# A change to a kernel

A Trainium2 kernel in raw Bass. Each change is traced through the code before it is run; then its result is given, and at the end why.

## The inputs

From the reference program:

~~~python
D_MODEL = 1024
BATCH = 1
SEQ = 256
DEPTH = 2
MEM_LEN = 256
N_EVEN = (DEPTH + 1) // 2
N_ODD = DEPTH // 2
MIX_WIDTH = D_MODEL
A_WIDTH = MIX_WIDTH // 2
A_CONV = 3
B_WIDTH = MIX_WIDTH - A_WIDTH
POOL_WINDOWS = (2, 4, 8, 16)
B_GROUP = B_WIDTH // len(POOL_WINDOWS)
IN_COLS = 3 * A_WIDTH + B_WIDTH
C_CONV = 31
XATTN_HEADS = 4
XATTN_HEAD_DIM = D_MODEL // XATTN_HEADS
D_FF = ((8 * D_MODEL // 3 + 255) // 256) * 256
N_EXPERTS = 8
TOP_K = 2
D_FF_EXPERT = 7 * D_MODEL // 2
EPS = 1e-6
HEAD_DIM = 64
ROPE_DIM = HEAD_DIM // 4
ROPE_THETA = 500000.0
NORM_EPS = 1e-6
NEG_INF = -1e30
FORCE_SCORE = 1e6
MOBA_HEADS = D_MODEL // (2 * HEAD_DIM)
MOBA_BLOCK = 256
MOBA_TOPK = 3
MOBA_QCHUNK = 32
DIFF_HEADS = D_MODEL // (4 * HEAD_DIM)
DIFF_VDIM = 2 * HEAD_DIM
DIFF_QCHUNK = 128
MOBA_W = MOBA_HEADS * HEAD_DIM
DIFF_QK_W = DIFF_HEADS * 2 * HEAD_DIM
DIFF_V_W = DIFF_HEADS * DIFF_VDIM
EVEN_IN = 3 * MOBA_W + 2 * DIFF_QK_W + DIFF_V_W
EVEN_MIX = MOBA_W + DIFF_V_W
def setup_inputs(seed=0):
    out = dict(first_inputs(seed))
    for name, value in second_inputs(seed + 1).items():
        if name != "x":
            out[name + "_2"] = value
    return out
def setup_inputs(seed=0):
    import zlib
    import numpy as np
    out = dict(_drawn_inputs(seed))
    spreads = {}
    factors = {'ev_pool_scale': 3.487,
     'od_ln_g': 2.895,
     'od_ln_b': 3.144,
     'xa_norm': 8.0,
     'xa_norm_mem': 3.671,
     'norm1_g_2': 8.0,
     'norm2_g_2': 4.464,
     'final_g_2': 8.281,
     'ev_lambda_2': 8.0,
     'ev_subln_g_2': 8.0,
     'od_cmp_pos_2': 5.312,
     'od_cmp_b1_2': 52.304,
     'od_cmp_b2_2': 64.0,
     'moe_bg_2': 8.0,
     'moe_be_2': 8.0}
    for name, (base, spread) in spreads.items():
        noise = np.random.default_rng([zlib.crc32(name.encode()), seed]).standard_normal(out[name].shape)
        drawn = base * np.exp(spread * noise) if base else spread * noise
        out[name] = jnp.asarray(drawn.astype(out[name].dtype))
    for name, factor in factors.items():
        out[name] = (out[name] * factor).astype(out[name].dtype)
    return out
~~~

## The kernel

This version passes the check below. Parts that the changes do not touch are left out, as marked.

~~~python
from contextlib import ExitStack
import concourse.bass as bass
import numpy as np
from concourse import mybir
F32 = mybir.dt.float32
I32 = mybir.dt.int32
BF16 = mybir.dt.bfloat16
ALU = mybir.AluOpType
ACT = mybir.ActivationFunctionType
AX = mybir.AxisListType
P = 128
T = 256
TC = T // P
D = 1024
KD = D // P
# ... lines 16 to 25 left out
HD = 64
MOBA_H, DIFF_H, NSA_H, NSA_KV = 8, 4, 16, 4
# ... lines 28 to 39 left out
    at = 0
# ... lines 41 to 50 left out
HP, QP = P // 2, P // 4
# ... lines 52 to 66 left out
        at, n = CONST[name]
# ... lines 68 to 140 left out
        self.b, self.n, self.freed, self.before = b, n, freed, before
class Block:
    def __init__(self, slot, landed, loads):
        self.slot, self.landed, self.loads = slot, landed, loads
        self.release = None
# ... lines 146 to 149 left out
def stacked_blocks_kernel(nc, A, consts_dram, counts_dram, slots_dram, out):
    with ExitStack() as ctx:
        def sb(name, shape, dt=F32):
            return ctx.enter_context(nc.sbuf_tensor(name, shape, dt))[:]
# ... lines 154 to 157 left out
        xn = sb("xn", [P, KD, T])
# ... lines 159 to 162 left out
        sq = sb("sq", [P, KD, T])
        att = sb("att", [P, 12 * T])
        rstd = sb("rstd", [P, T])
        const = sb("const", [P, NCONST])
        cols = sb("cols", [P, ROW_TILES * P])
        ones = sb("ones", [P, P])
        mean_of = sb("mean_of", [P, P])
        roots = sb("roots", [P, 3, 2 * DIFF_H])
# ... lines 171 to 176 stand in the diff
        cmp_w2 = sb("cmp_w2", [P, 2, CMP_F // P, HD])
        rowbias = sb("rowbias", [1, 2, EG + E2])
        b2v = sb("b2v", [1, HD])
        lamrow = sb("lamrow", [1, 4, HD])
        lam = sb("lam", [P, 8])
        cs = sb("cs", [P, KD])
        mod = sb("mod", [P, 2, 6, KD])
        scol = sb("scol", [P, 2, 2, KD])
# ... lines 185 to 218 left out
        PBUF = 4
# ... lines 220 to 271 left out
        g_ith = kT[:, 7, 24:24 + EG * EG].rearrange("p (i g) -> p i g", i=EG)
        g_prod = kT[:, 7, 176:176 + TC * EG * EG].rearrange("p (c i g) -> p c i g", c=TC, i=EG)
# ... lines 274 to 279 stand in the diff
            home = sq.rearrange("p k t -> p (k t)") if a.in_sq else att
            return home[:, a.i % 2 * WBLK:(a.i % 2 + 1) * WBLK]
        mixed = xn
        PSB = [ctx.enter_context(nc.psum_tensor(f"bank{b}", [P, 512], F32))[:] for b in range(8)]
# ... lines 284 to 291 left out
        no_bits, late_mask, early_mask = zeros[:, 0:P], zeros[:, 0:2 * P], zeros[:, P:2 * P]
# ... lines 293 to 295 left out
        bank_full = [sem(f"bank_full{b}") for b in range(8)]
# ... lines 297 to 309 left out
        h_ready = sem("h_ready")
        sq_ready = sem("sq_ready")
        var_ready = sem("var_ready")
        sum_ready = sem("sum_ready")
        scaled_ready = sem("scaled_ready")
        std_ready = sem("std_ready")
        root_ready = sem("root_ready")
# ... lines 317 to 331 left out
        raw_ready = sem("raw_ready")
        evened = sem("evened")
# ... lines 334 to 390 left out
        def fill(b, freed=None):
            bank_n[b] += 1
            if freed is None:
                free_n[b] += 1
                freed = (bank_free[b], free_n[b])
            last_fill[b] = Fill(b, bank_n[b], freed, last_fill[b])
            return last_fill[b]
        turn_at = [0]
        IDLE_BANK = 7
        def fill_turn(freed=None):
            turn_at[0] = (turn_at[0] + 1) % 4
            return fill(turn_at[0], freed)
        def count(sem, n):
            at = tally.get(sem.name, 0)
            tally[sem.name] = at + n
            return at
        def counted(sem):
            return tally.get(sem.name, 0)
# ... lines 409 to 427 left out
        def kblk(b):
            return slot_data(b).rearrange("p (k n) -> p k n", k=KD)
        def rblk(b):
            return slot_data(b).rearrange("p (k n) -> p k n", n=D)
        def col_load(W, at, n=WBLK, to=0):
            src = W[:, at:at + n].rearrange("(k p) n -> p k n", p=P)
            return lambda b: (kblk(b)[:, :, to:to + n], src)
        def row_load(W, at, n=WBLK, to=0):
# ... lines 436 to 463 left out
        def linear(W, c0, n, done, beside=None, starts=None):
# ... lines 465 to 476 left out
        def token_linear(W, c0, n, done, beside=None):
# ... lines 478 to 489 left out
        def root_of(st, freed, bank=None):
            st.var, st.std, st.root = count(var_ready, 1), count(std_ready, 1), count(root_ready, 1)
            st.fill = fill_turn(freed) if bank is None else fill(bank, freed)
            st.idle = last_fill[IDLE_BANK]
        def sum_of(st):
            st.sum, st.spread, st.added = count(sum_ready, 1), count(spread_ready, 1), 0
        def norm(h_at, to_xn=True, shifted=False, freed=None, bank=None):
            st = Stage()
            st.h, st.raw = h_at, None
            st.sq = count(sq_ready, 4)
            st.xn = count(xn_ready, KD) if to_xn else None
            st.scaled = count(scaled_ready, KD) if shifted else None
            if freed is None:
                freed = (scaled_ready, st.scaled + KD) if shifted else (xn_ready, st.xn + KD)
            root_of(st, freed, bank)
            sum_of(st)
            return st
        def raw_norm(h_at, raw):
            even = count(evened, 2)
            st = norm(h_at, freed=(evened, even + 2))
            st.even, st.raw, st.raws = even, raw, count(raw_ready, 4)
            return st
        def column_norm(h_at, raw, bank=None):
            st = Stage()
            st.h, st.sq, st.xn, st.scaled = h_at, count(sq_ready, 4), None, None
            root_of(st, (var_ready, counted(var_ready) + 1), bank)
# ... lines 516 to 521 stand in the diff
            st = Stage()
            st.width = T
            n_steps = -(-n_hidden // HSTEP)
            st.steps = []
            st.sg, st.used = counted(sg_ready), counted(hid_used)
# ... lines 527 to 571 left out
        def wide_steps(gate_up, down, paired, placed, after_first):
# ... lines 573 to 575 left out
            for d in range(N1 // 2 + 1):
                x = Stage()
                x.up_part = count(up_parted, 1) if d == N1 // 2 and not paired else None
                banks = ROUND_BANKS[d % 2]
# ... lines 580 to 615 left out
        ROUND_BANKS, RESULT_BANKS = ((0, 1, 2), (3, 6, 7)), (4, 5)
# ... lines 617 to 642 left out
        def maps(units, turned_at, begun=False, pairs=None):
# ... lines 644 to 714 left out
        ffn.units = [f for x in ffn.steps for f in x.units]
# ... lines 716 to 719 left out
        pw1.units = []
        for i in range(4):
            b = block(col_load(A["od_pw1_w"][0], i * T, T), col_load(A["od_pw1_w"][0], D + i * T, T, T))
            fs = [fill_turn((glu_ready, 2 * i + 2)), fill_turn((sg_ready, count(sg_ready, 2) + 2))]
# ... lines 724 to 728 left out
        conv.sq, conv.scaled = count(sq_ready, 4), None
# ... lines 730 to 738 left out
        route1.fill = fill_turn()
# ... lines 740 to 794 left out
        moe1[-1].h = counted(h_ready)
        moe1[-1].out = result_fills()
        moe1_last = len(blocks)
        slots_open[0] = SLOTS
        twin = Stage()
# ... lines 800 to 806 stand in the diff
            st = Stage()
            st.l = l
            st.norm = norm(h_at, shifted=True)
# ... lines 810 to 885 left out
            prev.h = counted(h_ready)
            prev.out = four_fills(h_ready)
            count(sg_ready, sum(2 if x.paired else 4 for x in st.groups))
            assert ada_made[0] == 2 * ADA_BLOCKS and not ada_left
            st.blocks_end = len(blocks)
            st.h = counted(h_ready)
# ... lines 892 to 899 stand in the diff
        MW = MOBA_H * HD
        units = []
        for n in range(4):
# ... lines 903 to 908 left out
            for s in range(2):
                for m in range(TC):
                    for half in range(2):
                        if n < 2:
                            hd = 2 * (2 * n + s) + half
                            u.values.append((2 * half + s, m, slice(half * HD, (half + 1) * HD), s * T,
                                             vtok[:, m, hd * HD:(hd + 1) * HD], m == 0, m == TC - 1))
                        else:
                            hd = 2 * (n - 2) + s
                            u.values.append((2 * half + s, m, slice(0, P), s * T,
                                             vtok[:, m, MW + hd * P:MW + (hd + 1) * P],
                                             m == 0 and half == 0, m == TC - 1 and half == 1))
# ... lines 921 to 927 stand in the diff
        ev2.va = token_linear(W2, 2 * MW, MW, proj_ready)
        ev2.att.score_fills(units[0], (6, 7))
        ev2.att.score_fills(units[1], (6, 7))
        ev2.vb = token_linear(W2, 5 * MW, MW, proj_ready)
# ... lines 932 to 935 left out
        ev2.sq, ev2.sub = count(sq_ready, 2), count(mix_ready, 2)
        ev2.heads = Stage()
        root_of(ev2.heads, (root_ready, counted(root_ready) + 1))
        ev2.spread = [fill_turn((mix_ready, ev2.sub + i + 1)) for i in range(2)]
        ev2.out = linear(A["ev_w_out_2"][0], 0, D, h_ready)
# ... lines 941 to 947 stand in the diff
        b.release = (bank_full[fs[1].b], fs[1].n)
        od2.kc, od2.vc = Stage(), Stage()
# ... lines 950 to 955 stand in the diff
            b = block(col_load(W3, QW + 2 * KW * (1 + i)))
            st.done = counted(proj_ready)
# ... lines 958 to 960 left out
            b.release = (bank_full[st.vu[-1][2].b], st.vu[-1][2].n)
            od2.kv.append(st)
        od2.gate_fill = fill_turn((gates_ready, 1))
        od2.q = linear(W3, 0, QW, proj_ready)
        for st in od2.kv:
            st.dup = counted(dup_ready)
            st.dup_fills = [fill(6 + g, (dup_ready, count(dup_ready, 1) + 1)) for g in range(2)]
        od2.q.rots = [fill(4 + i % 2) for i in range(4)]
        od2.q.rope = count(rope_ready, 4)
        od2.blk = count(blk_ready, 2)
        od2.cmp = []
# ... lines 972 to 985 left out
        for i, st in enumerate(od2.cmp):
            st.hid = count(cmp_ready, 2)
            st.hfill = fill_turn((cmp_ready, st.hid + 2))
        units = []
# ... lines 990 to 1004 left out
        od2.att = maps(units, (att, z[:, 8:14, :].rearrange("p k t -> p (k t)")), begun=True, pairs=SCORE_PAIRS)
        od2.att.score_fills(units[0], SCORE_PAIRS[0])
        for i, st in enumerate(od2.cmp):
            st.out = count(cmp_ready, 2)
            st.ofill = fill_turn((cmp_ready, st.out + 2))
        od2.csoft = count(csoft_ready, 4)
        od2.by_block = fill(5, (blockwise_ready, 1))
        od2.att.score_fills(units[1], SCORE_PAIRS[1])
        od2.cscore = fill(5, (csoft_ready, od2.csoft + 1))
        od2.att.rest(lambda: fill(TURN_BANKS[1], (csoft_ready, od2.csoft + 4)))
        od2.out = linear(A["od_w_out_2"][0], 0, D, h_ready)
# ... lines 1016 to 1053 left out
        def _(sp):
            def released(b):
                if b.release is not None:
                    sp.wait_ge(*b.release)
# ... lines 1058 to 1100 left out
            for st in moe2:
                group = None
                for i in range(at, st.blocks_end):
                    if i == moe1_last + 1:
                        sp.wait_ge(spread_ready, twin.spread + 1)
                    if i == moe2[0].blocks_end + 2:
                        sp.wait_ge(spread_ready, od2.norm.spread + 1)
# ... lines 1108 to 1140 left out
        def _(pool):
            nc.gpsimd.memset(ones[:], 1.0).then_inc(ones_set, 1)
            nc.gpsimd.memset(no_bits, 0.0).then_inc(ones_set, 1)
# ... lines 1144 to 1149 left out
        def _(pe):
            def open_bank(f):
                if f.before is not None:
                    pe.wait_ge(*f.before.freed)
                return PSB[f.b]
            def landed(b):
                pe.wait_ge(slot_landed[b.slot], b.landed)
            def unit(b, u, f, x, ready=None, middle=None):
                ps = open_bank(f)
                for c in range(2):
                    if c and middle is not None:
                        middle()
                    for k in range(KD):
                        if ready is not None and c == 0:
                            ready(k)
                        mm = nc.tensor.matmul(ps[:, c * T:(c + 1) * T],
# ... lines 1166 to 1171 stand in the diff
            def raws(st):
                return lambda k: pe.wait_ge(raw_ready, st.raws + k // 2 + 1)
            def raw_unit(st, i, b, u, f):
                if i == 0:
                    unit(b, u, f, st.raw, raws(st), lambda: pe_mean_squares(st, 0))
                    spread_root(st)
# ... lines 1178 to 1187 left out
            def pe_linear(st, x, ready):
                for i, (b, u, f) in enumerate(st.units):
                    if u == 0:
                        landed(b)
                    unit(b, u, f, x, ready if i == 0 else None)
                    sums_beside(st, i)
# ... lines 1194 to 1207 left out
            def normed(st):
                return lambda k: pe.wait_ge(xn_ready, st.xn + k + 1)
            def means(f, x, n, ready):
                ps = open_bank(f)
                for k in range(n):
                    if k == n - 2:
                        busy(conv.idle, 22)
                    pe.wait_ge(ready, k + 1)
                    mm = nc.tensor.matmul(ps[:, 0:T], mean_of[:], x[:, k, :], start=k == 0, stop=k == n - 1)
                mm.then_inc(bank_full[f.b], 1)
            def busy(idle, n):
                if idle is not None:
                    pe.wait_ge(*idle.freed)
                for _ in range(n):
                    nc.tensor.matmul(PSB[IDLE_BANK], no_bits, zero_row, start=True, stop=True)
            def spread_roots(to, first, done=spread_ready):
                for i in range(to.shape[1] // P):
                    mm = nc.tensor.transpose(to[:, i * P:(i + 1) * P], roots[:, 1, first + i:first + i + 1].to_broadcast([P, P]),
                                             ident)
                mm.then_inc(done, 1)
            def pe_mean_squares(st, n=10):
                if n:
                    busy(st.idle, n)
                pe.wait_ge(sum_ready, st.sum + 1)
                ps = open_bank(st.fill)
                for c in range(TC):
                    for j in range(2):
                        mm = nc.tensor.matmul(ps[:, c:c + 1], sq[:, j, c * P:(c + 1) * P], mean_of[:, 0:1],
                                              start=j == 0, stop=j == 1)
                mm.then_inc(bank_full[st.fill.b], 1)
            def spread_root(st):
                pe.wait_ge(root_ready, st.root + 1)
                spread_roots(PSB[st.fill.b][:, T:2 * T], 0)
# ... lines 1241 to 1243 left out
            def pe_norm(st, n=10):
                pe_mean_squares(st, n)
                pe_roots(st)
                busy(st.idle, 4 if st.scaled is not None else 2)
# ... lines 1248 to 1290 left out
            def pe_maps(st):
                units = st.units
                def scores(u):
# ... lines 1294 to 1303 left out
                    def late_rows(half, s):
                        q, k = u.score[half] if u.joint else u.score[s][half]
                        to = late[half] if u.joint else late[half][:, s * T:(s + 1) * T]
# ... lines 1307 to 1365 left out
            def pe_memory_kv(st, of=None):
                def ready(k):
                    pe.wait_ge(memn_ready, st.memn + k + 1)
# ... lines 1369 to 1388 left out
            def gate_up(x, of=None):
                landed(x.gate)
                landed(x.up)
                for j, f in enumerate(x.units):
                    ps = open_bank(f)
                    src = xn if of is None or j >= 2 else of.raw
                    ready = None if of is None else {0: raws(of), 2: normed(of)}.get(j)
# ... lines 1396 to 1417 left out
            def last_down(st):
# ... lines 1419 to 1422 left out
                for m in range(KD):
                    f = st.y[m // 2]
                    for j in range(x.n):
                        mm = nc.tensor.matmul(PSB[f.b][:, m % 2 * T:(m % 2 + 1) * T], rblk(x.down)[:, j, m * P:(m + 1) * P],
                                              hid[:, (st.n_steps - 1) % 2, j, :], start=False, stop=False,
                                              skip_group_check=True)
# ... lines 1429 to 1647 left out
            def open_y(st):
                pe.wait_ge(ones_set, 3)
                for f in st.y:
                    nc.tensor.matmul(open_bank(f), no_bits, zero_row, start=True, stop=False,
                                     skip_group_check=True)
            def close_y(st):
                for f in st.y:
                    nc.tensor.matmul(PSB[f.b], no_bits, zero_row, start=False, stop=True,
                                     skip_group_check=True).then_inc(bank_full[f.b], 1)
# ... lines 1657 to 1806 left out
            def pe_more():
                pe.wait_ge(excess_ready, 1)
                with pe.If(pe.value_load(order[0:1, E1:E1 + 1], min_val=0, max_val=T) > CAPS[0]):
                    for f in moe1[-1].out:
                        pe.wait_ge(*f.freed)
                    nc.tensor.matmul(PSB[0], no_bits, zero_row, start=True, stop=True).then_inc(more_down, 1)
                    for m, (rank, at, w) in enumerate(MORE):
# ... lines 1814 to 1819 left out
                        for half in range(2):
                            nc.tensor.matmul(PSB[4 + half], no_bits, zero_row, start=True, stop=False,
                                             skip_group_check=True)
# ... lines 1823 to 1841 left out
                        for half in range(2):
                            nc.tensor.matmul(PSB[4 + half], no_bits, zero_row, start=False, stop=True,
                                             skip_group_check=True).then_inc(more_full, 1)
# ... lines 1845 to 1920 left out
            pe_linear(pw2, mixed, lambda k: pe.wait_ge(mix_ready, conv.mix + k + 1))
# ... lines 1922 to 1930 left out
            for st in moe1:
# ... lines 1932 to 1942 left out
                for d, x in enumerate(st.doubles):
                    def middle():
                        if d:
                            for c in st.doubles[d - 1].c:
                                turn_chunk(c)
                        elif st.i:
                            scatter_slots(moe1[st.i - 1], st.i)
                        if d == 2:
                            place_slots(st)
# ... lines 1952 to 1956 left out
                if st.i + 1 < E1:
                    gather_tokens(moe1[st.i + 1])
# ... lines 1959 to 1980 stand in the diff
            pe.wait_ge(lam_ready, 1)
            ps = open_bank(ev2.lam_fill)
            nc.tensor.matmul(ps[:, 0:2], ones[0:1, :], lam[0:1, 6:8], start=True, stop=True)\
                .then_inc(bank_full[ev2.lam_fill.b], 1)
            pe_linear(r[3], xn, None)
# ... lines 1986 to 1999 left out
            for i in range(DIFF_H):
                pe.wait_ge(sq_ready, ev2.sq + i // 2 + 1)
                for c in range(TC):
                    mm = nc.tensor.matmul(ps[:, TC * i + c:TC * i + c + 1], sq[:, i, c * P:(c + 1) * P], mean_of[:, 0:1],
                                          start=True, stop=True)
            mm.then_inc(bank_full[f.b], 1)
            pe.wait_ge(root_ready, ev2.heads.root + 1)
            for i, f in enumerate(ev2.spread):
# ... lines 2008 to 2021 stand in the diff
                    rotate(od2.kc, 8)
            ps = open_bank(od2.gate_fill)
# ... lines 2024 to 2115 left out
            pe_linear(od2.out, mixed, lambda k: pe.wait_ge(mix_ready, od2.att.mix + k + 1))
# ... lines 2117 to 2126 left out
        def _(act):
            def full(f):
                act.wait_ge(bank_full[f.b], f.n)
                return PSB[f.b]
            def squares(st, x):
                for u in range(4):
                    act.wait_ge(h_ready, st.h - 3 + u)
                    nc.scalar.activation(sq[:, 2 * u:2 * u + 2, :], x[:, 2 * u:2 * u + 2, :], ACT.Square)\
                        .then_inc(sq_ready, 1)
            def root(st, n=TC):
                act.wait_ge(var_ready, st.var + 1)
                nc.scalar.activation(roots[:, 1, 0:n], roots[:, 0, 0:n], ACT.Sqrt).then_inc(std_ready, 1)
            def shift_rows(st, shift):
                for k in range(KD):
                    act.wait_ge(scaled_ready, st.scaled + k + 1)
                    nc.scalar.activation(xn[:, k, :], xn[:, k, :], ACT.Identity, bias=shift(k)).then_inc(xn_ready, 1)
            def copy_unit(st, dst, i, scale=None, of=None):
                b, u, f = st.units[i]
                d = dst(i)
                if of is not None and i < 2:
                    act.wait_ge(evened, of.even + i + 1)
                ps = full(f)[:, 0:2 * T]
                if len(d.shape) == 3:
                    ps = ps.rearrange("p (c t) -> p c t", c=2)
                if scale is None:
# ... lines 2152 to 2157 stand in the diff
            def pairs(x, at_chunk=0):
                return lambda i: x[:, at_chunk + 2 * i:at_chunk + 2 * i + 2, :]
            def tokens(c0=0):
                return lambda i: vtok[:, i % TC, c0 + i // TC * WBLK:c0 + (i // TC + 1) * WBLK]
            def act_attention(st, q_unit):
                def exps(j):
                    act.wait_ge(score_ready, st.score + j.i + 1)
                    p = p_att[:, j.i % PBUF]
                    for c in range(TC):
                        ins = nc.scalar.activation(p[:, c, 0:j.W], p[:, c, 0:j.W], ACT.Exp,
                                                   bias=mx[:, j.i % PBUF, c:c + 1], accum_out=den[:, j.i % PBUF, c:c + 1])
# ... lines 2169 to 2198 left out
            def act_maps(st):
                units = st.units
                def exps(u):
                    for half, f in enumerate(u.late_fill):
                        act.wait_ge(score_ready, st.score + 3 * u.i + half + 1)
                        for s in range(2):
                            at = 4 + 2 * half + s
                            ins = nc.scalar.activation(u.late[half][:, s, :], PSB[f.b][:, s * T:(s + 1) * T], ACT.Exp,
                                                       bias=u.less[:, at:at + 1], accum_out=u.mass[:, at:at + 1])
# ... lines 2208 to 2241 left out
            def act_gates(units, first=0, last=None, w=T, of=None):
                for i in range(first, len(units) if last is None else last):
                    if of is not None and i < 2:
                        act.wait_ge(evened, of.even + i + 1)
# ... lines 2246 to 2261 left out
            def silu(to, r, rows_, *tiles):
                for t in tiles:
                    act.wait_ge(*r.tile[t])
                nc.scalar.activation(to, PSB[r.fill.b][rows_, :], ACT.Silu).then_inc(sg_ready, 1)
# ... lines 2266 to 2304 left out
            def act_tokens_by_row(fills, of=None):
                for i, f in enumerate(fills):
                    to = xn_tok[:, i // 2, i % 2 * 512:(i % 2 + 1) * 512]
# ... lines 2308 to 2312 left out
                    else:
                        act.wait_ge(root_ready, of.root + 1)
                        nc.scalar.activation(to, full(f), ACT.Copy, scale=roots[:, 1, i // 2:i // 2 + 1]).then_inc(xtok_ready, 1)
# ... lines 2316 to 2431 left out
            for i in range(4):
# ... lines 2433 to 2436 left out
                else:
                    act.wait_ge(evened, norm_od.even + 2)
                for c in range(2):
                    nc.scalar.activation(sg[:, c, :], PSB[f.b][:, c * T:(c + 1) * T], ACT.Sigmoid,
                                         bias=col("od_pw1_b", KD + 2 * i + c)).then_inc(sg_ready, 1)
            act_memory_kv(kv1)
            for u in range(4):
                act.wait_ge(centred, u + 1)
                nc.scalar.activation(sq[:, 2 * u:2 * u + 2, :], conv_y[:, 2 * u:2 * u + 2, :], ACT.Square)\
                    .then_inc(sq_ready, 1)
# ... lines 2447 to 2488 left out
            squares(twin, h)
            root(twin, 2 * TC)
            shift_rows(twin, lambda k: mod[:, 0, 0, k:k + 1])
# ... lines 2492 to 2498 stand in the diff
            exps, rest = act_maps(ev2.att)
            copy_unit(ev2.va, tokens(), 0)
# ... lines 2501 to 2503 left out
            copy_units(ev2.vb, tokens(MW))
            rest()
            for u in range(2):
                act.wait_ge(mix_ready, ev2.att.mix + 2 + u + 1)
                nc.scalar.activation(sq[:, 2 * u:2 * u + 2, :], mixed[:, 4 + 2 * u:6 + 2 * u, :], ACT.Square)\
                    .then_inc(sq_ready, 1)
            root(ev2.heads, 2 * DIFF_H)
            act_experts(moe2[0])
# ... lines 2512 to 2519 stand in the diff
                    .then_inc(proj_ready, 1)
                for b, c, f in st.vu:
# ... lines 2522 to 2533 left out
            for i, st in enumerate(od2.cmp):
                ps = full(st.hfill)
                for fc in range(CMP_F // P):
                    src, bias = ps[:, 2 * fc * QP:2 * (fc + 1) * QP], col("od_cmp_b1_2", 2 * i + fc)
# ... lines 2538 to 2546 left out
            for i, st in enumerate(od2.cmp):
                ps = full(st.ofill)
                if i == 0:
                    for hb in range(2):
                        half = slice(hb * HD, (hb + 1) * HD)
                        nc.scalar.activation(kcmp[half, :, :, hb, :].rearrange("p c o n -> p o c n"),
                                             ps[half, 0:2 * QP].rearrange("p (o c n) -> p o c n", o=2, c=2),
                                             ACT.Identity, bias=col("cmp_b2k", 0)[half]).then_inc(cmp_ready, 1)
                else:
                    for e in range(2):
                        nc.scalar.activation(vcmp[:, :, e, :], ps[:, 0:2 * HD].rearrange("p (c d) -> p c d", c=2),
                                             ACT.Identity, scale=con("rowhalf")[:, e:e + 1]).then_inc(cmp_ready, 1)
# ... lines 2559 to 2571 left out
            act.wait_ge(root_ready, final2.root + 1)
            for half in range(2):
                nc.scalar.activation(x_tok[:, 0, half * 512:(half + 1) * 512], full(out_fills[2 * half]), ACT.Copy,
                                     scale=roots[:, 1, 0:1]).then_inc(rows_out[0], 1)
# ... lines 2576 to 2579 left out
        def _(dve):
# ... lines 2581 to 2587 left out
            def chain(ins):
                after(step(ins))
            def full(f):
                dve.wait_ge(bank_full[f.b], f.n)
                return PSB[f.b]
# ... lines 2593 to 2600 left out
            def mend_root(st, n):
# ... lines 2602 to 2606 left out
                nc.vector.scalar_tensor_tensor(y, a, 1.5, y, ALU.add, ALU.mult).then_inc(root_ready, 1)
# ... lines 2608 to 2611 left out
            def add_squares(st, upto=3):
                while st.added < upto:
                    st.added += 1
                    j = st.added
                    dve.wait_ge(sq_ready, st.sq + j + 1)
# ... lines 2617 to 2621 left out
            def raw_pair(st, g, i):
                dve.wait_ge(h_ready, st.h - 3 + i)
                for k in (2 * i, 2 * i + 1):
                    ins = nc.vector.tensor_scalar(st.raw[:, k, :], h[:, k, :], g(k), None, ALU.mult)
                ins.then_inc(raw_ready, 1)
            def squares_behind(st, i):
                if st is None:
                    return
                if st.raw is not None:
# ... lines 2631 to 2636 stand in the diff
            def normalise_raw(st, first):
                add_squares(st)
                root = root_rows(st)
                chain(nc.vector.tensor_copy(rstd, root))
                even(first)
                dve.wait_ge(raw_ready, st.raws + 4)
                for u in range(4):
# ... lines 2644 to 2650 stand in the diff
                else:
                    add_squares(st)
                    root = root_rows(st)
                if given is not None:
                    dve.wait_ge(*given)
                dve.wait_ge(h_ready, st.h)
# ... lines 2657 to 2662 stand in the diff
            def steps_beside(steps):
                for x in steps:
                    if x is not None:
                        ada_step(x)
            def add_units(st, then=None):
                for i, (b, u, f) in enumerate(st.units):
# ... lines 2669 to 2671 left out
                    nc.vector.tensor_tensor(hp, full(f).rearrange("p (c t) -> p c t", c=2), hp, ALU.add)\
                        .then_inc(h_ready, 1)
                    squares_behind(then, i)
            def add_chunks(fills, s, op0, op1=ALU.add, then=None):
                for i, f in enumerate(fills):
# ... lines 2677 to 2681 left out
                    ins.then_inc(h_ready, 1)
                    squares_behind(then, i)
            def add_sums(fills, then):
                for i, f in enumerate(fills):
                    hp = h[:, 2 * i:2 * i + 2, :]
                    nc.vector.tensor_tensor(hp, full(f).rearrange("p (c t) -> p c t", c=2), hp, ALU.add)\
                        .then_inc(h_ready, 1)
# ... lines 2689 to 2799 left out
            def paired_product(st, s):
                x = st.steps[s]
                to = token_buffer(x)
# ... lines 2803 to 2817 left out
            def triple_first(st, x, weights=None):
                c0 = x.c[0]
                to = token_buffer(c0)
# ... lines 2821 to 2834 left out
            def triple_third(st, x, weights=None):
                c1 = x.c[1]
                to = token_buffer(c1)
# ... lines 2838 to 2840 left out
                tile_product(to[0:HP, :], c1, x.three, slice(HP, P), 2, 3, weights=weights).then_inc(c1.made[0], 1)
# ... lines 2842 to 2857 left out
            def add_scattered(st):
                dve.wait_ge(h_ready, st.h)
                for i, f in enumerate(st.out):
                    hp = h[:, 2 * i:2 * i + 2, :]
                    nc.vector.tensor_tensor(hp, full(f).rearrange("p (c t) -> p c t", c=2), hp, ALU.add)\
                        .then_inc(h_ready, 1)
            def ada_columns(adas):
                for a in adas:
                    l, b = a.i // ADA_BLOCKS, a.i % ADA_BLOCKS
                    c0 = b * (WBLK // P)
                    to = mod[:, l].rearrange("p m k -> p (m k)")[:, c0:c0 + 4]
# ... lines 2869 to 3021 left out
            def dve_experts(st):
# ... lines 3023 to 3036 left out
                def paired_group_product(x, i):
                    c = x.c[i]
                    to, ps = token_buffer(c), full(c.pair.fill)
# ... lines 3040 to 3074 left out
            def dve_excess(st):
# ... lines 3076 to 3078 left out
                with dve.If(dve.value_load(most2[0:1, l:l + 1], min_val=0, max_val=T) > GROUP_CAP):
                    dve.wait_ge(h_ready, st.h)
# ... lines 3081 to 3115 left out
            def dve_more():
                PER = 4 + HC * N1 + 2 + 4
                dve.wait_ge(excess_ready, 1)
                dve.wait_ge(h_ready, twin.h)
# ... lines 3120 to 3134 left out
            def turned_tokens(i, f):
                nc.vector.tensor_copy((h, memT)[i // 4][:, 2 * (i % 4):2 * (i % 4) + 2, :],
                                      full(f).rearrange("p (c t) -> p c t", c=2)).then_inc(h_ready, 1)
# ... lines 3138 to 3165 left out
            root = PSB[norm_mem.fill.b][:, T:2 * T]
            for u in range(4):
                mp = memT[:, 2 * u:2 * u + 2, :]
                nc.vector.tensor_tensor(mp, mp, twice(root), ALU.mult).then_inc(mem_scaled, 1)
# ... lines 3170 to 3242 left out
            root = root_rows(conv)
# ... lines 3244 to 3257 left out
            for st in moe1:
# ... lines 3259 to 3275 left out
                            after_it = moe1[st.i + 1]
                            take_slots(after_it.rank, after_it.width).then_inc(gather_ready, 1)
                if not st.paired:
# ... lines 3279 to 3284 stand in the diff
            nc.vector.scalar_tensor_tensor(v12, v1, EPS, ps[:, 1, :], ALU.mult, ALU.add).then_inc(var_ready, 1)
            mend_root(twin, 2 * TC)
            dve.wait_ge(spread_ready, twin.spread + 1)
            dve.wait_ge(h_ready, twin.h)
# ... lines 3289 to 3294 stand in the diff
                                                     ALU.mult, ALU.mult)
                if k % 2:
                    ins.then_inc(h_ready, 1)
            prod = sq[0:1, 0, 0:2 * HD].rearrange("p (i d) -> p i d", i=2)
# ... lines 3299 to 3322 left out
            for i, f in enumerate(ev2.spread):
                y = mixed[:, 4 + 2 * i:6 + 2 * i, :]
                nc.vector.scalar_tensor_tensor(y, y, subg, full(f).rearrange("p (c t) -> p c t", c=2), ALU.mult, ALU.mult)\
                    .then_inc(mix_ready, 1)
# ... lines 3327 to 3333 stand in the diff
            for i, pos in enumerate(("pos_k", "pos_v")):
                if i:
                    dve.wait_ge(proj_ready, od2.vc.done + 1)
# ... lines 3337 to 3381 left out
            dve.wait_ge(root_ready, final2.root + 1)
# ... lines 3383 to 3411 left out
~~~

## The check

Each version is built for the chip and then run in the instruction-level simulator with its race detector on. The run must end, and the outputs must be finite and agree with the reference within bounds. A version can fail by a data race, a semaphore race, a deadlock, NaN or inf, wrong values, a read of memory that it has not written, or a refusal by the build. The simulator fills memory that was never written with NaN and refuses most reads of bytes that still belong to an earlier tile.

## Change 1, to the kernel above

~~~diff
--- before.py
+++ after.py
@@ -171,6 +171,7 @@
         twin_mean = sb("twin_mean", [P, KD, 2])
         twin_scale = sb("twin_scale", [P, KD])
         zeros = sb("zeros", [P, 512], BF16)
+        shift_out = sb("shift_out", [P, 2, 2])
         router1 = sb("router1", [P, KD, E1])
         router2 = sb("router2", [P, 2, KD, EG + E2])
         gate_w = sb("gate_w", [P, KD, 3 * NSA_H])
@@ -274,6 +275,7 @@
         g_order, g_load = kT[:, 7, 232:232 + EG], kT[:, 7, 236:236 + EG]
         comb_by = kT[:, 7, 224:224 + TC * EPG].rearrange("p (c n) -> p c n", c=TC)
         order_f = kT[:, 7, 128:128 + E1 + 1]
+        raw_shifted = att[:, 0:KD * (T + 2)].rearrange("p (k t) -> p k t", k=KD)
         def flat(i, g, n):
             return rt[:, i].rearrange("p c n -> p (c n)")[:, 0:g * n].rearrange("p (g n) -> p g n", g=g)
         def ada_acc(a):
@@ -516,6 +518,11 @@
             st.sum, st.added = count(sum_ready, 1), 0
             st.raw, st.raws = raw, count(raw_ready, 4)
             return st
+        def raw_units(st, units, banks):
+            st.raw_units = [(b, u, [f, fill(bank, f.freed)]) for (b, u, f), bank in zip(units, banks)]
+            b, u, fills = st.raw_units[-1]
+            b.release = (bank_full[fills[1].b], fills[1].n)
+            st.raws, st.even = count(raw_ready, 4), count(evened, 2)
         N1 = E1_FF // HSTEP
         chunks = []
         def ffn_steps(n_hidden, gate_up, down, ada_at=(), after_first=None):
@@ -800,7 +807,7 @@
         twin.h = counted(h_ready)
         twin.sq, twin.xn, twin.scaled = count(sq_ready, 4), count(xn_ready, KD), count(scaled_ready, KD)
         twin.spread = count(spread_ready, 1)
-        root_of(twin, (scaled_ready, twin.scaled + KD))
+        root_of(twin, (evened, counted(evened) + 2))
         twin.again = fill_turn((h_ready, twin.h + 4))
         count(h_ready, 4)
         def experts(l, h_at):
@@ -892,8 +899,10 @@
             return st
         W2 = A["ev_w_in_2"][0]
         ev2 = Stage()
-        def rope_linear(W, c0, n):
+        def rope_linear(W, c0, n, raw=None):
             st = linear(W, c0, n, proj_ready)
+            if raw is not None:
+                raw_units(raw, st.units, (4, 5))
             st.rots = [fill(4 + i % 4) for i in range(len(st.units))]
             st.rope = count(rope_ready, len(st.units))
             return st
@@ -921,7 +930,8 @@
             u.scaler = None if n < 2 else "lambda"
             u.evac = (slice(0, 2 * T), mixed[:, 2 * n:2 * n + 2, :])
             units.append(u)
-        ev2.ropes = [rope_linear(W2, at * MW, MW) for at in (0, 1, 3)]
+        ev2.ropes = [rope_linear(W2, 0, MW, twin)]
+        ev2.ropes += [rope_linear(W2, at * MW, MW) for at in (1, 3)]
         ev2.lam_fill = fill_turn()
         ev2.ropes.append(rope_linear(W2, 4 * MW, MW))
         ev2.att = maps(units, (att, kT.rearrange("p k t -> p (k t)")), begun=True)
@@ -941,7 +951,7 @@
         moe2 = [experts(0, ev2.out.end)]
         W3 = A["od_w_in_2"][0]
         od2 = Stage()
-        od2.norm = norm(moe2[0].h, shifted=True)
+        od2.norm = norm(moe2[0].h, shifted=True, freed=(evened, counted(evened) + 2))
         QW, KW = NSA_H * HD, NSA_KV * HD
         b = block(col_load(W3, QW))
         fs = [fill_turn((proj_ready, count(proj_ready, 1) + 1)) for _ in range(2)]
@@ -950,6 +960,7 @@
         od2.kc.units, od2.vc.units = [(b, 0, fs[0])], [(b, 1, fs[1])]
         od2.kc.rots, od2.kc.rope = [fill(4)], count(rope_ready, 1)
         od2.kc.done, od2.vc.done = fs[0].freed[1] - 1, fs[1].freed[1] - 1
+        raw_units(od2.norm, [(b, 0, fs[0]), (b, 1, fs[1])], (5, 6))
         od2.kv = []
         for i in range(2):
             st = Stage()
@@ -1166,6 +1177,18 @@
                                               kblk(b)[:, k, u * T + c * P:u * T + (c + 1) * P], x[:, k, :],
                                               start=k == 0, stop=k == KD - 1)
                 mm.then_inc(bank_full[f.b], 1)
+            def shifted_unit(st, i, ready=None, middle=None):
+                b, u, fills = st.raw_units[i]
+                for c, f in enumerate(fills):
+                    if c and middle is not None:
+                        middle()
+                    ps = open_bank(f)
+                    for k in range(KD):
+                        if ready is not None and c == 0:
+                            ready(k)
+                        mm = nc.tensor.matmul(ps[:, 0:T + 2], kblk(b)[:, k, u * T + c * P:u * T + (c + 1) * P],
+                                              raw_shifted[:, k, :], start=k == 0, stop=k == KD - 1)
+                    mm.then_inc(bank_full[f.b], 1)
             def sums_beside(st, i):
                 if st.beside[i] is not None:
                     ada_sums(st.beside[i].ada)
@@ -1959,22 +1982,25 @@
                 down_chunk(x.c[0])
             scatter_slots(moe1[-1], E1)
             pe_more()
-            ps = open_bank(twin.fill)
-            nc.tensor.matmul(ps[:, 0:2 * TC], no_bits, no_bits[:, 0:2 * TC], start=True, stop=False, skip_group_check=True)
-            for k in range(KD):
-                if k % 2 == 0:
-                    pe.wait_ge(sq_ready, twin.sq + k // 2 + 1)
-                for c in range(TC):
-                    mm = nc.tensor.matmul(ps[:, 2 * c:2 * c + 2], sq[:, k, c * P:(c + 1) * P], twin_mean[:, k, :],
-                                          start=False, stop=k == KD - 1, skip_group_check=True)
-            mm.then_inc(bank_full[twin.fill.b], 1)
-            busy(twin.idle, 5)
-            pe.wait_ge(root_ready, twin.root + 1)
-            spread_roots(ps[:, T:2 * T], 2)
-            spread_roots(open_bank(twin.again)[:, 0:T], 0, bank_full[twin.again.b])
+            def twin_means():
+                ps = open_bank(twin.fill)
+                nc.tensor.matmul(ps[:, 0:2 * TC], no_bits, no_bits[:, 0:2 * TC], start=True, stop=False, skip_group_check=True)
+                for k in range(KD):
+                    if k % 2 == 0:
+                        pe.wait_ge(sq_ready, twin.sq + k // 2 + 1)
+                    for c in range(TC):
+                        mm = nc.tensor.matmul(ps[:, 2 * c:2 * c + 2], sq[:, k, c * P:(c + 1) * P], twin_mean[:, k, :],
+                                              start=False, stop=k == KD - 1, skip_group_check=True)
+                mm.then_inc(bank_full[twin.fill.b], 1)
+            def twin_spread():
+                pe.wait_ge(root_ready, twin.root + 1)
+                spread_roots(PSB[twin.fill.b][:, T:2 * T], 2)
+                spread_roots(open_bank(twin.again)[:, 0:T], 0, bank_full[twin.again.b])
             r = ev2.ropes
-            pe_linear(r[0], xn, normed(twin))
-            pe_linear(r[1], xn, None)
+            landed(r[0].units[0][0])
+            shifted_unit(twin, 0, raws(twin), twin_means)
+            shifted_unit(twin, 1, None, twin_spread)
+            pe_linear(r[1], xn, normed(twin))
             rotate(r[0], 0)
             pe_linear(r[2], xn, None)
             rotate(r[1], 4)
@@ -2008,14 +2034,13 @@
                 spread_roots(open_bank(f), 4 * i, bank_full[f.b])
             pe_linear(ev2.out, mixed, lambda k: pe.wait_ge(mix_ready, ev2.sub + k // 2 - 1) if k in (4, 6) else None)
             pe_experts(moe2[0])
-            pe_norm(od2.norm)
             landed(od2.kc.units[0][0])
-            unit(*od2.kc.units[0], xn, normed(od2.norm))
-            unit(*od2.vc.units[0], xn)
+            shifted_unit(od2.norm, 0, raws(od2.norm), lambda: pe_mean_squares(od2.norm, 0))
+            shifted_unit(od2.norm, 1, None, lambda: spread_root(od2.norm))
             for i, st in enumerate(od2.kv):
                 b, u, f = st.ku
                 landed(b)
-                unit(b, u, f, xn)
+                unit(b, u, f, xn, normed(od2.norm) if i == 0 else None)
                 for b, c, f in st.vu:
                     token_unit(b, c, f, xn, KW, KW)
                 if i == 0:
@@ -2152,6 +2177,13 @@
                     nc.scalar.copy(d, ps).then_inc(f.freed[0], 1)
                 else:
                     nc.scalar.activation(d, ps, ACT.Copy, scale=scale).then_inc(f.freed[0], 1)
+            def copy_shifted(st, to, scale=1.0):
+                for i, (b, u, fills) in enumerate(st.raw_units):
+                    act.wait_ge(evened, st.even + i + 1)
+                    for c, f in enumerate(fills):
+                        ins = nc.scalar.activation(to[:, 2 * i + c, :], full(f)[:, 0:T], ACT.Identity, scale=scale,
+                                                   bias=shift_out[:, i, c:c + 1])
+                    ins.then_inc(fills[0].freed[0], 1)
             def copy_units(st, dst, scale=None):
                 for i in range(len(st.units)):
                     copy_unit(st, dst, i, scale)
@@ -2492,7 +2524,7 @@
             act.wait_ge(lam_step, 1)
             nc.scalar.activation(lam[0:1, 4:6], lam[0:1, 2:4], ACT.Exp).then_inc(lam_step, 1)
             r = ev2.ropes
-            copy_units(r[0], pairs(z), HD ** -0.5)
+            copy_shifted(twin, z, HD ** -0.5)
             copy_units(r[1], pairs(z, 4))
             copy_units(r[2], pairs(z, 8), HD ** -0.5)
             copy_units(r[3], pairs(z, 12))
@@ -2512,8 +2544,7 @@
             squares(od2.norm, h)
             root(od2.norm)
             shift_rows(od2.norm, lambda k: mod[:, 1, 0, k:k + 1])
-            copy_units(od2.kc, pairs(z, 8))
-            copy_units(od2.vc, pairs(z, 10))
+            copy_shifted(od2.norm, z[:, 8:12, :])
             for i, st in enumerate(od2.kv):
                 f = st.ku[2]
                 nc.scalar.copy(z[:, 12 + 2 * i:14 + 2 * i, :], full(f).rearrange("p (c t) -> p c t", c=2))\
@@ -2631,6 +2662,20 @@
                     raw_pair(st, st.g, i)
                 if i >= 2:
                     add_squares(st, 1 if i == 2 else 3)
+            def raw_with_shift(st, g, shift):
+                nc.vector.tensor_copy(raw_shifted[:, :, T:T + 2], shift.unsqueeze(2).to_broadcast([P, KD, 2]))
+                for i in range(4):
+                    for k in (2 * i, 2 * i + 1):
+                        ins = nc.vector.tensor_scalar(raw_shifted[:, k, 0:T], h[:, k, :], g(k), None, ALU.mult)
+                    ins.then_inc(raw_ready, 1)
+            def even_shifted(st, root, scale=1.0):
+                chain(nc.vector.tensor_copy(rstd, root))
+                for i, (b, u, fills) in enumerate(st.raw_units):
+                    for c, f in enumerate(fills):
+                        ps = full(f)
+                        nc.vector.tensor_scalar(shift_out[:, i, c:c + 1], ps[:, T:T + 1], scale, None, ALU.mult)
+                        ins = nc.vector.tensor_tensor(ps[:, 0:T], ps[:, 0:T], rstd, ALU.mult)
+                    ins.then_inc(evened, 1)
             def even(f):
                 ps = full(f).rearrange("p (c t) -> p c t", c=2)
                 nc.vector.tensor_tensor(ps, ps, twice(rstd), ALU.mult).then_inc(evened, 1)
@@ -2644,7 +2689,7 @@
                     at = slice(2 * u, 2 * u + 2)
                     nc.vector.tensor_tensor(xn[:, at, :], st.raw[:, at, :], twice(root), ALU.mult).then_inc(xn_ready, 2)
                 dve.wait_ge(xn_ready, st.xn + KD)
-            def normalise(st, g, shifted=False, given=None, rooted=False):
+            def normalise(st, g, shifted=False, given=None, rooted=False, then=None):
                 if rooted:
                     dve.wait_ge(spread_ready, st.spread + 1)
                     root = PSB[st.fill.b][:, T:2 * T]
@@ -2657,6 +2702,8 @@
                 for k in range(KD):
                     nc.vector.scalar_tensor_tensor(xn[:, k, :], h[:, k, :], g(k), root, ALU.mult, ALU.mult)\
                         .then_inc(scaled_ready if shifted else xn_ready, 1)
+                if then is not None:
+                    then(root)
                 dve.wait_ge(xn_ready, st.xn + KD)
             def vec(name, at_row=0):
                 return lambda k: col(name, at_row + k)
@@ -3279,6 +3326,7 @@
                     add_halves(st)
             add_scattered(moe1[-1])
             dve_more()
+            raw_with_shift(twin, lambda k: twin_scale[:, k:k + 1], mod[:, 0, 0, :])
             ps = full(twin.fill)[:, 0:2 * TC].rearrange("p (c m) -> p m c", m=2)
             v1, v12 = roots[:, 0, 0:TC], roots[:, 0, TC:2 * TC]
             chain(nc.vector.tensor_scalar(v1, ps[:, 0, :], EPS, None, ALU.add))
@@ -3289,6 +3337,7 @@
             for k in range(KD):
                 nc.vector.scalar_tensor_tensor(xn[:, k, :], h[:, k, :], twin_scale[:, k:k + 1], PSB[twin.fill.b][:, T:2 * T],
                                                ALU.mult, ALU.mult).then_inc(scaled_ready, 1)
+            even_shifted(twin, PSB[twin.fill.b][:, T:2 * T], HD ** -0.5)
             ps = full(twin.again)[:, 0:T]
             for k in range(KD):
                 ins = nc.vector.scalar_tensor_tensor(h[:, k, :], h[:, k, :], col("final_norm", k), ps,
@@ -3327,7 +3376,9 @@
                 dve.wait_ge(mix_ready, ev2.sub + i + 1)
             add_chunks([f for b, u, f in ev2.out.units], lambda k: mod[:, 0, 2, k:k + 1], ALU.mult, then=moe2[0].norm)
             dve_experts(moe2[0])
-            normalise(od2.norm, lambda k: scol[:, 1, 0, k:k + 1], shifted=True)
+            raw_with_shift(od2.norm, lambda k: scol[:, 1, 0, k:k + 1], mod[:, 1, 0, :])
+            normalise(od2.norm, lambda k: scol[:, 1, 0, k:k + 1], shifted=True,
+                      then=lambda root: even_shifted(od2.norm, root))
             step(nc.vector.memset(cmp_blk[:, :, :, :, NCMP:], 0.0))
             step(nc.vector.memset(kcmp, 0.0))
             rotary(od2.kc, 8)
~~~

### Trace

1. Inventory, in diff order.
- `shift_out` [P,2,2] F32 is new, 16 bytes per partition.
- `raw_shifted` is a view of `att`.
- `raw_units` adds a second fill per unit and counts 4 on `raw_ready` and 2 on `evened`.
- `twin.fill` is now freed by `evened`.
- The first rope linear gets extra banks (4, 5).
- `od2.norm` is freed by `evened`, with extra banks (5, 6).
- PE gets `shifted_unit`. The twin means and spreads move inside two shifted units, and `busy(twin.idle, 5)` and `pe_norm(od2.norm)` go.
- ACT gets `copy_shifted`.
- DVE gets `raw_with_shift`, `even_shifted` and a `then` hook in `normalise`.

2. Shapes. `att` has 12*256 = 3072 columns and the view takes 8*258 = 2064. A matmul output `ps[:, 0:T + 2]` is 258 fp32, within the 512 of one bank. Stationary slices run `u*T+c*P`: 0, 128, 256, 384, each 128 wide. These are in bounds.

3. Arithmetic. Each output is W·(g·h) in columns 0..255 and W·shift in column 256. `even_shifted` multiplies the first by the root. It stores `scale` times the second. ACT computes scale*in + bias with the same scale, which gives scale*(root*W·gh + W·shift), the old xn projection. Destinations `2 * i + c` cover chunks 0..3 of z, or 8..11 for od2, as `pairs` did. Values agree.

4. Operand rules. `tensor_tensor(ps, ps, rstd)` has one PSUM input and writes fp32. The root is first copied to SBUF `rstd` under `chain`. The bias `shift_out[:, i, c:c+1]` is [P,1] in SBUF. All are legal.

5. Twin banks. Call the turn bank of `twin.fill` t. Then `again` is t+1 and units 0 and 1 are t+2 and t+3 (mod 4), with second fills on 4 and 5. Rope 1 reopens t, waiting for `evened` +2. No `evened` count lies between `root_of(twin, ...)` and `raw_units`, so the target is the second increment of `even_shifted`. The root reads by the scaled loop and the `rstd` copy precede it on DVE. Closed by `ins.then_inc(evened, 1)` at i = 1.

6. Could the twin sequence deadlock? PE runs unit 0 c=0 after `raw_ready`, which DVE posts before `full(twin.fill)`. PE then runs `twin_means` and c=1. Unit 1 c=0 runs, then `twin_spread` waits for the root. DVE gets the means, ACT's root follows, DVE mends it, and PE spreads and finishes c=1. DVE scales xn, then evens. ACT shifts xn, waits for `lam_step` and copies. DVE reaches the lambda work after `even_shifted`, without needing ACT's copy. Rope 1's use of t+1 waits for `h_ready` +4, also after `even_shifted`. No cycle.

7. Slots. SP waits for the twin spread only at `moe1_last + 1`. Block `moe1_last` is the first rope block, so `landed` can complete. In od2 the shared kc/vc block is at `blocks_end` and the wait is at `blocks_end + 2`. Both releases now name the last raw fill, after all weight reads.

8. Counts. `fill(bank, f.freed)` shares the unit's `proj_ready` target. `copy_shifted` increments once per unit, after both banks are copied: two increments, as before. `bank_full` is bumped once for each fill.

9. od2 banks. `od2.norm.fill` is t, fs are t+1 and t+2, and the extras are 5 and 6. kc's rotation on 4 follows. `spread_root` still spreads the root, and `normed(od2.norm)` moves to the first kv unit, so xn is guarded there. While ACT copies one unit's banks, DVE evens other banks. Bank collisions do not arise.

10. `att` reuse. PE reads the view before the score maps write `att`, and those depend on later PE fills. For the twin, the earlier users in `ada_acc` have readers partly in left-out lines; these give no printed conflict.

11. The reads of h in `raw_with_shift`. Its lines are a `tensor_copy`, then `tensor_scalar(raw_shifted[:, k, 0:T], h[:, k, :], g(k), ...)`, with no wait at all. DVE itself wrote h just before. The Trainium skill's VectorE page states that the DRAIN does not make a same-engine read-after-write safe and that a semaphore is the ordering. The kernel follows that: `raw_pair` opens with `dve.wait_ge(h_ready, st.h - 3 + i)` right behind the DVE add that produced the pair, and `add_scattered` and `normalise` also wait for `h_ready`. Is there a wait before the new calls?

12. Twin call. `add_scattered(moe1[-1])` raises `h_ready` to `twin.h`, then `dve_more()` runs `dve.wait_ge(h_ready, twin.h)` in its opening lines. That closes the ordinary path. Any writes in its conditional body are in left-out lines.

13. od2 call. `dve_experts(moe2[0])` ends the layer; the new call follows directly. The printed wait near its end, in `dve_excess`, is `dve.wait_ge(h_ready, st.h)` inside `with dve.If(... > GROUP_CAP)`, so it is skipped when no group overflows. Before the change the next reader was `normalise`, which ran `add_squares` (waits on `sq_ready`) and `dve.wait_ge(h_ready, st.h)` before touching h. The new read is placed ahead of both. For k = 0 to 7 the reads of h meet the last residual adds with no printed wait. An intervening `tensor_copy` helps timing only; it is not a completion order. The tail of `dve_experts` is left out, so an unconditional wait there cannot be excluded.

14. Other DVE chains. `rstd` is chained. `shift_out` is read by ACT after `evened`. The raw columns T:T+2 precede the first `raw_ready` increment on the same queue. These hold.

15. Weighing. Banks, counts, slots, shapes and values trace cleanly. The remaining weakness is the unguarded DVE read of h in `raw_with_shift` before od2, where the former guards stand after it. The forecast is a data race on h, tempered by the unseen tail of `dve_experts`.

Verdict before the run: it fails with a data race (chance of passing: 46 in 100).

### Result

The version failed with a data race.

~~~text
RaceCondition: Single-core race (core 0)
READ(h) without proper synchronization with prior op WRITE(h) which is DVE instruction #1281, but this READ is only synchronized with DVE instructions through #1280.
Prior Instruction I-20017 : DVE TensorScalarPtr wait:S[bank_full0]>=91 out=[dt.float32@h_set:[[2048, 128], [1, 256]]] in=[dt.float32@bank0_set:[[512, 128], [1, 256]], dt.float32@mod_set+40:[[96, 128], [1, 1]], dt.float32@h_set:[[2048, 128], [1, 256]]] op0=AluOpType.mult reverse0=False op1=AluOpType.add reverse1=False apply_transpose=False is_tensor_scalar_addr=False is_scalar_tensor_tensor=True is_tensor_tensor_scan=False negate_second_output=False 
Current Instruction I-20132 : DVE TensorScalarPtr out=[dt.float32@att_set:[[3072, 128], [1, 256]]] in=[dt.float32@h_set:[[2048, 128], [1, 256]], dt.float32@scol_set+16:[[32, 128], [1, 1]]] op0=AluOpType.mult reverse0=False op1=AluOpType.bypass reverse1=False apply_transpose=False is_tensor_scalar_addr=False is_scalar_tensor_tensor=False is_tensor_tensor_scan=False negate_second_output=False 
~~~

## Trying a fix

Step 13 found this fault: DVE I-20017 writes h, chunk 0 (mod_set+40, bank0), as #1281, and I-20132, the first `tensor_scalar` of `raw_with_shift`, reads it (scol_set+16) synchronised only through #1280. A wait for `st.h` inside the helper serves both calls.

~~~diff
--- before.py
+++ after.py
@@ -2664,4 +2664,5 @@
                     add_squares(st, 1 if i == 2 else 3)
             def raw_with_shift(st, g, shift):
+                dve.wait_ge(h_ready, st.h)
                 nc.vector.tensor_copy(raw_shifted[:, :, T:T + 2], shift.unsqueeze(2).to_broadcast([P, KD, 2]))
                 for i in range(4):
~~~

For od2, `st.h` is `moe2[0].h`, the count once all residual adds of that layer outside the conditional body of `dve_excess` have finished, so every read of h follows those writes. The twin already waits for `twin.h`. No count or space changes, and only earlier increments are awaited, so a deadlock is unlikely. The main risk is a second race in the od2 raw path, such as reuse of `att`, that the first message hid. Chance of passing: 82 in 100.

The patched version passed the check.

The run confirms that the wait at the head of `raw_with_shift` ends the reported race, and the check reports no second one; the patched version was not run on a chip. It cures the fault, with slightly more order than needed: the first pair of multiplies waits for the last residual add, and the shift copy, which reads no `h`, waits too. The twin call already had `dve.wait_ge(h_ready, twin.h)` in `dve_more`.

## Why change 1 failed

The deciding rule, from the message and the VectorE page: queue order alone does not order a same-engine read after write; a semaphore does. Before the change, `dve.wait_ge(h_ready, st.h)` in `normalise` stood ahead of the next reads. Harm on a chip is not settled: that page says one intervening DVE operation removes the measured staleness, and the shift's `tensor_copy` stands between.

The trace in hindsight. The forecast was right, by the right cause. Step 13 decided it, resting on step 11.

Step 13 was incomplete on "helps timing only": the VectorE page records that one intervening DVE operation removed the measured staleness, which bears on a chip though not on the checker.

Step 13 also left open the unseen tail of `dve_experts`; the message settles that no wait there covers the reported write. Steps 10 and 12 left unseen lines open. The patched version passed with the banks, counts and `att` view unchanged, so the doubts those steps left did not fail the check.

To carry over. When a new VectorE read is put in front of an existing consumer of a buffer that VectorE itself wrote, check that some semaphore wait or explicit drain that covers those writes comes before the new read; the consumer's own wait may now stand after it. For the harm on a chip, count the operations between writer and reader as well.
